# A change to a kernel

A Trainium2 kernel in raw Bass. Each change is traced through the code before it is run; then its result is given, and at the end why.

## The inputs

From the reference program:

~~~python
D_MODEL = 2048
BATCH = 1
SEQ = 512
DEPTH = 2
CHUNK = 64
HEAD_DIM = 64
D_MIX = D_MODEL
A_HEADS = (D_MIX // 2) // HEAD_DIM
A_WIDTH = A_HEADS * HEAD_DIM
A_LEFT_CHUNKS = 8
A_BAND = (A_LEFT_CHUNKS + 1) * CHUNK
MAX_REL_DIST = 128
B_HEADS = (D_MIX - A_WIDTH) // HEAD_DIM
B_WIDTH = B_HEADS * HEAD_DIM
B_KV_HEADS = max(1, B_HEADS // 8)
B_KV_WIDTH = B_KV_HEADS * HEAD_DIM
B_WINDOW = 128
B_BAND_CHUNKS = max(1, B_WINDOW // CHUNK)
B_BAND = B_BAND_CHUNKS * CHUNK
ROPE_THETA = 10000.0
EPS = 1e-6
NEG = -1e30
COL_SIZES = [A_WIDTH, A_WIDTH, A_WIDTH, A_WIDTH, B_WIDTH, B_KV_WIDTH, B_KV_WIDTH, B_WIDTH]
D_IN = sum(COL_SIZES)
SPLITS = [int(v) for v in np.cumsum(COL_SIZES)[:-1]]
kernel_name = "hybrid_chunked_relbias_swa_sink_gated"
_drawn_inputs = setup_inputs
def setup_inputs(seed: int = 0) -> dict:
    key = jax.random.key(seed)
    ks = jax.random.split(key, 8)
    x = jax.random.normal(ks[0], (BATCH, SEQ, D_MODEL), jnp.float32)
    norm_g = 1.0 + 0.02 * jax.random.normal(ks[1], (DEPTH, D_MODEL), jnp.float32)
    w_in = jax.random.normal(ks[2], (DEPTH, D_MODEL, D_IN), jnp.float32) * (D_MODEL ** -0.5)
    a_rel_bias = 0.1 * jax.random.normal(ks[3], (DEPTH, A_HEADS, 2 * MAX_REL_DIST + 1), jnp.float32)
    b_sinks = 0.5 * jax.random.normal(ks[4], (DEPTH, B_HEADS), jnp.float32)
    w_out = jax.random.normal(ks[5], (DEPTH, D_MIX, D_MODEL), jnp.float32) * (D_MIX ** -0.5)
    final_norm_g = 1.0 + 0.02 * jax.random.normal(ks[6], (D_MODEL,), jnp.float32)
    return {"x": x, "norm_g": norm_g, "w_in": w_in, "a_rel_bias": a_rel_bias,
            "b_sinks": b_sinks, "w_out": w_out, "final_norm_g": final_norm_g}
def setup_inputs(seed=0):
    import zlib
    import numpy as np
    out = dict(_drawn_inputs(seed))
    spreads = {}
    factors = {'norm_g': 8.0, 'a_rel_bias': 8.0, 'b_sinks': 8.0, 'final_norm_g': 2.79}
    for name, (base, spread) in spreads.items():
        noise = np.random.default_rng([zlib.crc32(name.encode()), seed]).standard_normal(out[name].shape)
        drawn = base * np.exp(spread * noise) if base else spread * noise
        out[name] = __import__('jax').numpy.asarray(drawn.astype(out[name].dtype))
    for name, factor in factors.items():
        out[name] = (out[name] * factor).astype(out[name].dtype)
    return out
~~~

## The kernel

This version passes the check below. Parts that the changes do not touch are left out, as marked.

~~~python
from contextlib import ExitStack
import numpy as np
import concourse.bass as bass
from concourse import mybir
F32 = mybir.dt.float32
F32R = mybir.dt.float32r
ALU = mybir.AluOpType
ACT = mybir.ActivationFunctionType
P = 128
SEQ = 512
D_MODEL = 2048
DEPTH = 2
HEAD_DIM = 64
CHUNK = 64
# ... lines 15 to 17 left out
REL = 257
EPS = 1e-6
ROPE_THETA = 10000.0
SCALE = HEAD_DIM ** -0.5
NEG = -1e30
LOWEST = 3.0e38
KT = D_MODEL // P
QT = SEQ // P
PAIRS = A_WIDTH // P
PTS = 4
KC = KT // PTS
A_SLOTS = 4 * PAIRS
IN_TILES = (4 * A_WIDTH + 2 * B_WIDTH + 2 * KV_WIDTH) // P
OUT_TILES = D_MODEL // P
TILES = IN_TILES + OUT_TILES
W_PAD = 2
E_A = 8
E_B = 4
E_LAYER = PAIRS * (E_A + E_B)
V_LAYER = PAIRS + 1
ROPES = PAIRS + 1
ROWS_LAYER = 2 * (PAIRS - 1) * (PTS - 1)
PV_A = (6, 11)
PV_B = (5, 7)
TURN_A = tuple(range(2, 2 + E_A))
TURN_B = (2, 3, 5, 6)
# ... lines 44 to 49 stand in the diff
PT_B = 896
PT_COLS = 2 * PT_B
N_CONST = 5
def trunk(nc, xT, w, rb, sinks, gains, cos, sin, eye, flip, ext, xs, out):
    with ExitStack() as ctx:
# ... lines 55 to 58 left out
        def sem(name):
            return ctx.enter_context(nc.semaphore(name))
        act_hi = sb("act_hi", [P, KT, SEQ], F32R)
        act_lo = sb("act_lo", [P, KT, SEQ], F32R)
        xy = sb("xy", [P, KT, SEQ])
        w_raw = sb("w_raw", [P, 2, KT * P])
        w_hi = sb("w_hi", [P, 2, KT * P], F32R)
        w_lo = sb("w_lo", [P, 2, KT * P], F32R)
# ... lines 67 to 73 left out
        probs = sb("probs", [P, 2, SEQ])
        temp = sb("temp", [P, 7, SEQ])
        rstd = sb("rstd", [P, SEQ])
        r_cols = sb("r_cols", [P, QT])
        cos_sb = sb("cos_sb", [P, SEQ])
        sin_sb = sb("sin_sb", [P, SEQ])
        eye_sb = sb("eye_sb", [P, P])
        flip_sb = sb("flip_sb", [P, P])
        ones_sb = sb("ones_sb", [P, P])
        mask_b = sb("mask_b", [P, 192])
        gain_sb = sb("gain_sb", [P, (DEPTH + 1) * KT])
        nsink = sb("nsink", [P, DEPTH * 2 * PAIRS])
        psink = sb("psink", [P, DEPTH * 2 * PAIRS])
        psink_now = sb("psink_now", [P, 2])
        nsink_now = sb("nsink_now", [P, 2])
        eps_sb = sb("eps_sb", [P, 1])
        scrap = sb("scrap", [P, 2])
# ... lines 91 to 95 left out
        t_q, t_k, t_sw, t_ot, t_gate, t_graw, t_cos = (temp[:, i, :] for i in range(7))
        t_v = t_q
        res = [t_q, t_k]
        sq = [t_sw, t_ot]
        acc = [t_graw, t_gate]
        ext_sb = temp[0:2 * PAIRS * DEPTH, 0:2, :].rearrange("p a b -> p (a b)")[:, 0:EXT]
# ... lines 102 to 104 left out
        ps_s = [bank("ps_s0"), bank("ps_s1")]
        ps_t = [bank("ps_t0"), bank("ps_t1")]
        ps_o = [bank("ps_o0"), bank("ps_o1")]
        const_in = sem("const_in")
        gains_in = sem("gains_in")
        const_set = sem("const_set")
        rb_in = sem("rb_in")
        ext_made = sem("ext_made")
# ... lines 113 to 119 stand in the diff
        h_lo_done = sem("h_lo_done")
        w_hi_done = sem("w_hi_done")
        w_lo_done = sem("w_lo_done")
        proj_done = sem("proj_done")
        rows_done = sem("rows_done")
# ... lines 125 to 131 stand in the diff
        sqrt_done = sem("sqrt_done")
        root_done = sem("root_done")
        spread_done = sem("spread_done")
# ... lines 135 to 137 left out
        q_hi_done = sem("q_hi_done")
        q_done = sem("q_done")
        k_hi_done = sem("k_hi_done")
        k_done = sem("k_done")
# ... lines 142 to 161 left out
        y_hi_done = sem("y_hi_done")
        y_lo_done = [sem("y_lo_done0"), sem("y_lo_done1")]
        res_in = [sem("res_in0"), sem("res_in1")]
# ... lines 165 to 170 stand in the diff
        w_v = w.rearrange("n p c -> (n p) c")
        block = ctx.enter_context(nc.Block())
        def tile0(L):
# ... lines 174 to 182 left out
        def chunk(c):
            return slice(c * KC * P, (c + 1) * KC * P)
# ... lines 185 to 188 left out
        def xy_tile(j):
            if isinstance(j, int):
                return xy[:, j, :]
            return xy[:, bass.ds(j, 1), :].rearrange("p o s -> p (o s)")
        def turned_views(kind, pt, ps, e):
            if kind == "a":
                i = e % QT
                first = pt[:, i * P:(i + 1) * P]
                dst = bass.AP(tensor=first.tensor, offset=first.offset,
                              ap=[list(first.ap[0]), [PT_STEP, i + 1], [1, P]])
                return dst, ps[:, 0:(i + 1) * P].rearrange("p (k c) -> p k c", c=P)
            first = e // 2 * PT_B
# ... lines 201 to 208 stand in the diff
        def _(sp):
            def prefetch(T, s):
                sp.wait_ge(w_lo_done, T * PTS + (s + 1) * PTS)
                sp.dma_start(w_raw[:, s % 2, :], w_v[bass.ds(T * P + (s + 2) * P, P), :]).then_inc(w_in[s % 2], 16)
            def load_strips(L, a):
                pair = ext[bass.ds((L * PAIRS + a) * 2, 2), :]
                top = bass.AP(tensor=pair.tensor, offset=pair.offset, ap=[[1, 64], [EXT, 2], [1, SEQ]])
                end = bass.AP(tensor=pair.tensor, offset=pair.offset + 64, ap=[[1, 64], [EXT, 2], [1, SEQ - CHUNK]])
# ... lines 217 to 249 stand in the diff
                load_strips(L, 0)
                with sp.Fori(1, PAIRS) as u:
                    for s in range(4):
                        prefetch(T + u * 4, s)
                    load_strips(L, u)
                for s in range(4):
                    prefetch(T + A_SLOTS, s)
                with sp.Fori(1, PAIRS) as u:
# ... lines 258 to 264 stand in the diff
                    prefetch(T + IN_TILES, s)
# ... lines 266 to 281 stand in the diff
                wh = w_hi[:, n % 2, k * P:(k + 1) * P]
                wl = w_lo[:, n % 2, k * P:(k + 1) * P]
# ... lines 284 to 295 stand in the diff
                    mm = product(ps[:, :], s, k, k == 0, last)
                    if last:
                        mm.then_inc(proj_done, 1)
                if count:
                    mm.then_inc(rows_done, 1)
            def wait_bank(T, s):
                pe.wait_ge(proj_free, T + (s - 1))
            def turn_v(v):
                pe.wait_ge(proj_free, v)
                for t in range(QT):
                    mm = pe.transpose(ps_o[0][:, t * P:(t + 1) * P], t_v[:, t * P:(t + 1) * P], eye_sb[:, :])
                mm.then_inc(v_turned, 1)
            def scores_a(g, v, e0, e):
                h, i = divmod(e, QT)
                if e == 0:
                    pe.wait_ge(q_done, g + 1)
                    pe.wait_ge(k_done, v + 1)
# ... lines 313 to 315 left out
                dst = ps_s[e % 2][:, 0:n]
                qs = q_st[:, h, i * P:(i + 1) * P]
                pe.matmul(dst, qs, k_hi2[:, h, 0:n], start=True, stop=False)
                pe.matmul(dst, qs, k_lo2[:, h, 0:n], start=False, stop=True).then_inc(s_done, 1)
            def turn_a(e0, e):
# ... lines 321 to 327 left out
                mm.then_inc(turned, 1)
# ... lines 329 to 405 left out
            def mean_square(L):
                for src, ready, count in ((acc[1], acc_done[1], L * (KT // 2 - 1) + (KT // 2 - 1)),
                                          (acc[0], acc_done[0], L * (KT // 2) + KT // 2),
                                          (sq[1], sq_done, L * KT + KT)):
                    pe.wait_ge(ready, count)
                    for t in range(QT):
                        mm = pe.matmul(ps_s[0][:, t:t + 1], src[:, t * P:(t + 1) * P], ones_sb[:, 0:1],
                                       start=src is acc[1] and t == 0, stop=src is sq[1] and t == QT - 1,
                                       skip_group_check=True)
                mm.then_inc(ms_done, 1)
            def spread(L):
                pe.wait_ge(root_done, L + 1)
                for t in range(QT):
                    mm = pe.matmul(ps_s[1][:, t * P:(t + 1) * P], r_cols[:, t:t + 1].to_broadcast([P, P]), eye_sb[:, :],
                                   start=True, stop=True)
                mm.then_inc(spread_done, 1)
            pe.sem_inc(proj_done, 1)
            pe.sem_inc(rows_done, PTS - 1)
# ... lines 424 to 440 stand in the diff
                unit(T + (A_SLOTS + 4), 2, att_b(L, 0, 0), True)
                with pe.Fori(2, PAIRS // 2 + 1) as u:
                    unit(T + (u * 2 + (A_SLOTS + 2)), 2, att_b(L, u - 1, 0), False)
# ... lines 444 to 453 left out
                for pt in range(PTS):
                    attend(last_att, pt)
                    for k, part in passes[pt * n:(pt + 1) * n]:
                        if part == "hi":
                            if k % KC == 0:
                                pe.wait_ge(w_lo_done, O * PTS + (k // KC + 1))
# ... lines 460 to 462 left out
                        mm = pe.matmul(ps_proj[0][:, :], (w_lo if part == "lo of w" else w_hi)[:, 0, k * P:(k + 1) * P],
                                       (act_lo if part == "lo" else act_hi)[:, k, :],
                                       start=k == 0 and part == "hi", stop=False)
                mm.then_inc(part_done, 1)
# ... lines 467 to 470 left out
                for s in range(2):
                    project(O, s, PTS - 1, ks=[KT - 1], ready=y_ready if s == 0 else None)
                with pe.Fori(1, OUT_TILES // 2) as o:
                    for s in range(2):
                        pe.wait_ge(x_ready, L * KT + (o * 2 + (KT + s - 1)))
                        for pt in range(PTS):
                            project(O + o * 2, s, pt, count=s == 1 and pt < PTS - 1)
            mean_square(DEPTH)
            spread(DEPTH)
        @block.scalar
        def _(act):
            def copy(dst, src, scale=1.0):
                return nc.scalar.activation(dst, src, ACT.Copy, scale=scale)
            def split_w(T, s, c, part=None):
                if c == 0:
                    act.wait_ge(w_in[s % 2], T * 8 + ((s - s % 2) * 8 + 16))
                if part is not None and c == 0:
                    act.wait_ge(part_done, part + 1)
                if c == (0 if part is None else PTS - 1):
                    act.wait_ge(proj_done, T + s)
                copy(w_hi[:, s % 2, chunk(c)], w_raw[:, s % 2, chunk(c)]).then_inc(w_hi_done, 1)
            def hi_v_a(v):
                act.wait_ge(v_turned, v + 1)
                copy(v_st[:, 0:1024].rearrange("p (t r c) -> p t r c", t=QT, c=64)[:, :, 0::3, :],
                     ps_o[0][:, :].rearrange("p (t r c) -> p t r c", t=QT, c=64)).then_inc(v_hi_done, 1)
            def hi_v_b(v):
                act.wait_ge(v_turned, v + 1)
                for kv in range(2):
                    src = ps_o[0][:, :].rearrange("p (t r c) -> p t r c", t=QT, c=64)[:, :, kv, :]
                    copy(b_v[:, kv, :, 0:64], src)
                    last = copy(b_v[:, kv, :, 128:192], src)
                last.then_inc(v_hi_done, 1)
            def hi_q(src_ready, g, reverse):
                src_ready()
                for h in range(2):
                    rows = slice(64 * h, 64 * h + 64)
                    dst = q_st[rows, h, :].rearrange("p (t c) -> p t c", t=QT)
                    src = t_q[rows, :].rearrange("p (t c) -> p t c", t=QT)
                    last = copy(dst, src[:, :, ::-1] if reverse else src, scale=SCALE)
                last.then_inc(q_hi_done, 1)
            def hi_k(src_ready):
# ... lines 512 to 515 left out
                last.then_inc(k_hi_done, 1)
# ... lines 517 to 545 left out
            def half_out(g, h):
                act.wait_ge(o_done, g * 2 + (h + 1))
                copy(t_ot[64 * h:64 * h + 64, :], ps_o[h][64 - 64 * h:128 - 64 * h, :]).then_inc(o_half, 1)
# ... lines 549 to 551 left out
            def attend(att, p, other=lambda: None):
                kind, g, v, e0, kv = att
                steps, turn, pv = (E_A, TURN_A, PV_A) if kind == "a" else (E_B, TURN_B, PV_B)
# ... lines 555 to 562 left out
            def square(L, j, half, par):
                act.wait_ge(x_ready, L * KT + (j + 1))
                act.wait_ge(acc_done[par], L * (KT // 2 - par) + half)
                nc.scalar.activation(sq[par], xy_tile(j), ACT.Square).then_inc(sq_done, 1)
            def unit(T, L, slots, att, last, nxt, extra=()):
                for s in range(slots):
                    for pt in range(PTS):
# ... lines 570 to 575 left out
                        if p == 1 and att is not None:
                            gate(T, -4 if att[0] == "a" or last == "vb" else -1, att[1])
                        duties(T, L, p, nxt)
                        if p >= slots * PTS - len(extra):
                            extra[p - slots * PTS]()
# ... lines 581 to 589 stand in the diff
                        hi_q(lambda: act.wait_ge(rope_done, L * ROPES + 1), g, False)
                    if p == 14:
                        hi_k(lambda: act.wait_ge(rope_done, L * ROPES + 2))
                if kind == "b":
                    if p == 6:
                        hi_q(lambda: act.wait_ge(rope_done, v), g, False)
            def load_table(column):
                copy(scrap[:, column:column + 1], eps_sb[:, :])
            def root(L):
                act.wait_ge(ms_done, L + 1)
# ... lines 600 to 617 stand in the diff
                        act.wait_ge(proj_done, T + 1)
# ... lines 619 to 639 stand in the diff
                unit(T + (A_SLOTS + 4), L, 2, att_b(L, 0, 0), "vb", ("b", pair_b(L, 1), L * ROPES + 3))
                with act.Fori(2, PAIRS // 2 + 1) as u:
# ... lines 642 to 648 left out
                def hi_y(k):
                    if k % KC == 0 and k // KC < PTS - 1:
                        act.wait_ge(rows_done, L * ROWS_LAYER + (ROWS_LAYER // 2 + k // KC + 1))
                    if k == KT - KC:
                        act.wait_ge(proj_done, O + 1)
                    if k in (0, KT - 2, KT - 1):
                        act.wait_ge(y_done, pair_b(L, PAIRS - 1) + {0: -1, KT - 2: 0, KT - 1: 1}[k])
                    copy(act_hi[:, k, :], xy[:, k, :]).then_inc(y_hi_done, 1)
# ... lines 657 to 678 left out
                square(L + 1, 0, 0, 0)
                with act.Fori(1, OUT_TILES // 2) as o:
                    for s in range(2):
                        for pt in range(PTS):
# ... lines 683 to 690 stand in the diff
                if scale is None:
                    return nc.vector.tensor_tensor(dst, src, hi, ALU.subtract)
                return nc.vector.scalar_tensor_tensor(out=dst, in0=src, scalar=scale, in1=hi, op0=ALU.mult,
                                                      op1=ALU.subtract)
            def split_w(T, s, c):
# ... lines 696 to 701 stand in the diff
                                               op0=ALU.mult, op1=ALU.mult).then_inc(proj_free, 1)
            def swap(T, s, src):
                dve.wait_ge(proj_free, T + (s + 1))
                for r in range(4):
                    last = nc.vector.tensor_copy(t_sw[32 * r:32 * r + 32, :], src[32 * (r ^ 1):32 * (r ^ 1) + 32, :])
                last.then_inc(swapped, 1)
            def lo_q(g, reverse):
                dve.wait_ge(q_hi_done, g + 1)
                for h in range(2):
                    own, other = slice(64 * h, 64 * h + 64), slice(64 - 64 * h, 128 - 64 * h)
                    dst = q_st[other, h, :].rearrange("p (t c) -> p t c", t=QT)
                    hi = q_st[own, h, :].bitcast(F32).rearrange("p (t c) -> p t c", t=QT)
                    src = t_q[own, :].rearrange("p (t c) -> p t c", t=QT)
                    last = low(dst, src[:, :, ::-1] if reverse else src, hi, SCALE)
                last.then_inc(q_done, 1)
            def lo_k(v):
                dve.wait_ge(k_hi_done, v + 1)
                for h in range(2):
                    own = slice(64 * h, 64 * h + 64)
                    for half in range(2):
                        last = low(k_lo2[64 * half:64 * half + 64, h, :], t_k[own, :], k_hi2[own, h, :].bitcast(F32))
                last.then_inc(k_done, 1)
# ... lines 724 to 781 left out
            def gated(g, tile):
                dve.wait_ge(o_sum, g * 2 + 2)
                dve.wait_ge(gate_done, g + 1)
                nc.vector.tensor_tensor(xy_tile(tile), xy_tile(tile), t_gate, ALU.mult).then_inc(y_done, 1)
            def gate(g):
                dve.wait_ge(tanh_done, g + 1)
                nc.vector.scalar_tensor_tensor(out=t_gate, in0=t_gate, scalar=1.0, in1=t_graw, op0=ALU.add,
                                               op1=ALU.mult).then_inc(gate_done, 1)
            def take_sinks(L, b):
                col = (L * PAIRS + b) * 2
                nc.vector.tensor_copy(nsink_now[:, :], nsink[:, bass.ds(col, 2)]).then_inc(sink_copied, 1)
                nc.vector.tensor_copy(psink_now[:, :], psink[:, bass.ds(col, 2)]).then_inc(sink_copied, 1)
                dve.wait_ge(sink_copied, col + 2)
            def attend(att, p, L, ab, tile, other=lambda: None):
                kind, g, v, e0, kv = att
                steps, turn, pv = (E_A, TURN_A, PV_A) if kind == "a" else (E_B, TURN_B, PV_B)
# ... lines 798 to 810 left out
                if p < steps:
                    invert(kind, e0, p, (L * PAIRS + ab) * E_B)
            def duties(T, L, p, nxt):
                kind, g, v, b = nxt
# ... lines 815 to 828 stand in the diff
                        take(T, 1, t_q)
                        lo_q(g, True)
                    if p == 12:
                        take(T, 2, t_k)
# ... lines 833 to 870 left out
            def residual(L, j, half, par, n):
                dve.wait_ge(proj_done, n + 2)
                dve.wait_ge(res_in[par], (L * (OUT_TILES // 2) + half) * 16 + 16)
                nc.vector.tensor_tensor(xy_tile(j), ps_proj[par][:, :], res[par], ALU.add
                                        ).then_inc(x_ready, 1)
                dve.wait_ge(x_ready, L * KT + (KT + 1 + j))
                dve.sem_inc(proj_free, 1)
            def last_residual(L):
                dve.wait_ge(proj_done, tile0(L) + 1)
                dve.wait_ge(res_in[1], L * (OUT_TILES // 2 * 16))
                nc.vector.tensor_tensor(xy[:, KT - 1, :], ps_proj[1][:, :], res[1], ALU.add).then_inc(x_ready, 1)
                dve.wait_ge(x_ready, L * KT + KT)
                dve.sem_inc(proj_free, 1)
            def sum_odd(L, j, half, src=sq[1]):
                dve.wait_ge(sq_done, L * KT + (j + 1))
                if isinstance(half, int) and half == 0:
                    nc.vector.tensor_copy(acc[1], src).then_inc(acc_done[1], 1)
                else:
                    dve.wait_ge(acc_done[1], L * (KT // 2 - 1) + half)
                    nc.vector.tensor_tensor(acc[1], acc[1], src, ALU.add).then_inc(acc_done[1], 1)
            def invert_root(L):
                dve.wait_ge(sqrt_done, L + 1)
                nc.vector.reciprocal(r_cols[:, :], r_cols[:, :]).then_inc(root_done, 1)
            def take_rstd(L):
                dve.wait_ge(spread_done, L + 1)
                nc.vector.tensor_copy(rstd[:, :], ps_s[1][:, :]).then_inc(rstd_done, 1)
                dve.wait_ge(rstd_done, L + 1)
            nc.vector.memset(ones_sb[:, :], 1.0).then_inc(const_set, 1)
            nc.vector.memset(eps_sb[:, :], EPS).then_inc(const_set, 1)
# ... lines 900 to 903 left out
            nc.vector.memset(strips[64:P, :, SEQ - CHUNK:SEQ], NEG).then_inc(const_set, 1)
            with dve.Fori(0, DEPTH) as L:
                T = tile0(L)
# ... lines 907 to 941 stand in the diff
                     ("b0", pair_b(L, 0), L * V_LAYER + PAIRS, 0))
                dve.wait_ge(pads_zero, L + 1)
                carry_wait(dve)
# ... lines 945 to 953 left out
                def lo_y(k):
                    if k % 2:
                        dve.wait_ge(y_hi_done, L * KT + (k + 1))
                        low(act_lo[:, k, :], xy[:, k, :], act_hi[:, k, :].bitcast(F32)).then_inc(y_lo_done[1], 1)
# ... lines 958 to 977 left out
                for first in (True, False):
# ... lines 979 to 988 left out
                    else:
                        with dve.Fori(2, OUT_TILES // 2) as o:
                            body(o)
# ... lines 992 to 1011 stand in the diff
                pool.wait_ge(swapped, r + 1)
# ... lines 1013 to 1034 stand in the diff
                rope(B + 1, t_q, L * ROPES)
                rope(B + 2, t_k, L * ROPES + 1)
                pool.wait_ge(turned, step_b(L, 0))
                carry_wait(pool)
                for c in (0, 256):
                    last = nc.gpsimd.memset(probs[:, :, c:c + CHUNK], 0.0)
                last.then_inc(pads_zero, 1)
                with pool.Fori(1, PAIRS) as b:
                    rope(B + (b * 2 + 2), t_q, L * ROPES + (b + 1))
                for k in range(0, KT, 2):
                    pool.wait_ge(y_hi_done, L * KT + (k + 1))
                    nc.gpsimd.tensor_tensor(act_lo[:, k, :], xy[:, k, :], act_hi[:, k, :].bitcast(F32),
                                            ALU.subtract).then_inc(y_lo_done[0], 1)
# ... lines 1048 to 1053 stand in the diff
    ang = np.arange(SEQ, dtype=f32)[None, :] * inv[:, None]
    c, s = np.cos(ang).astype(f32), np.sin(ang).astype(f32)
    return np.concatenate([c, c, c, c]), np.concatenate([-s, s, -s, s])
# ... lines 1057 to 1069 left out
def kernel(**inputs):
    import concourse.bacc as bacc
    from concourse.bass_utils import run_bass_kernel_spmd
    x, w_in, w_out = inputs["x"], inputs["w_in"], inputs["w_out"]
    w = np.zeros((DEPTH * TILES + W_PAD, P, KT * P), w_in.dtype)
    for layer in range(DEPTH):
        for n in range(TILES):
            src = (w_in[layer][:, tile_columns()[n]:tile_columns()[n] + P] if n < IN_TILES
# ... lines 1078 to 1080 left out
    cos, sin = tables()
    arrays = {
# ... lines 1083 to 1089 left out
        "eye": np.eye(P, dtype=np.float32),
        "flip": np.ascontiguousarray(np.eye(P, dtype=np.float32)[::-1]),
    }
    nc = bacc.Bacc("TRN2", target_bir_lowering=False, num_devices=1)
# ... lines 1094 to 1100 stand in the diff
    return np.ascontiguousarray(r.results[0]["out"].T)[None]
~~~

## The check

Each version is built for the chip and then run in the instruction-level simulator with its race detector on. The run must end, and the outputs must be finite and agree with the reference within bounds. A version can fail by a data race, a semaphore race, a deadlock, NaN or inf, wrong values, a read of memory that it has not written, or a refusal by the build. The simulator fills memory that was never written with NaN and refuses most reads of bytes that still belong to an earlier tile.

## Change 1, to the kernel above

~~~diff
--- before.py
+++ after.py
@@ -44,6 +44,8 @@
 N_SET = 7
 X_TILES = (2, 2, 4, 4, 4)
 X_FIRST = tuple(sum(X_TILES[:c]) for c in range(len(X_TILES)))
+OUT_POOL = (0, 1, 2, 3, 4, 5)
+OUT_DVE = tuple(k for k in range(KT) if k not in OUT_POOL)
 OUT_KS = (range(0, 3), range(3, 6), range(6, 10), range(10, KT - 1))
 EXT = 640
 PT_STEP = 384
@@ -113,7 +115,7 @@
         ext_out = sem("ext_out")
         x_in = [sem(f"x_in{c}") for c in range(len(X_TILES))]
         w_in = [sem("w_in0"), sem("w_in1")]
-        w_first = [sem(f"w_first{c}") for c in range(PTS - 1)] + [w_in[0]]
+        w_first = [[sem(f"w_first{n}_{c}") for c in range(PTS - 1)] + [w_in[n % 2]] for n in range(3)]
         x_ready = sem("x_ready")
         x_stored = sem("x_stored")
         h_hi_done = sem("h_hi_done")
@@ -125,7 +127,6 @@
         part_done = sem("part_done")
         proj_free = sem("proj_free")
         sq_done = sem("sq_done")
-        sq_even_done = sem("sq_even_done")
         nsink_set = sem("nsink_set")
         acc_done = [sem("acc_done0"), sem("acc_done1")]
         ms_done = sem("ms_done")
@@ -165,6 +166,9 @@
         pads_zero = sem("pads_zero")
         sink_copied = sem("sink_copied")
         out_made = sem("out_made")
+        pool_made = sem("pool_made")
+        gained = sem("gained")
+        final_rstd = sem("final_rstd")
         carried = sem("carried")
         out_stored = sem("out_stored")
         xT_v = xT.rearrange("(k p) s -> p k s", p=P)
@@ -201,8 +205,12 @@
             if e % 2 == 0:
                 return pt[:, first:first + 384], ps[:, 0:384]
             return pt[:, first + 384:first + PT_B], ps[:, :]
-        def sq_odd(j):
-            return sq[1] if j % 4 == 3 else probs[:, 0, :]
+        def sq_first(j):
+            if j % 2:
+                return sq[1] if j % 4 == 3 else probs[:, 0, :]
+            return sq[0] if j % 4 == 2 else probs[:, 1, :]
+        def turn(n, c):
+            return c * 2 + n + 1
         def carry_wait(eng):
             eng.sem_inc(carried, 1)
         @block.sync
@@ -217,33 +225,47 @@
                 sp.dma_start(strips[0:64, :, :], top).then_inc(strips_in, 16)
                 sp.dma_start(strips[64:P, :, 0:SEQ - CHUNK], end).then_inc(strips_in, 16)
             def load_residual(L, j, par):
-                sp.dma_start(res[par], xs[bass.ds(L * (KT * P) + j * P, P), :]).then_inc(res_in[par], 16)
+                with sp.If(L < 1):
+                    rows = xT[j * P:(j + 1) * P, :] if isinstance(j, int) else xT[bass.ds(j * P, P), :]
+                    sp.dma_start(res[par], rows).then_inc(res_in[par], 16)
+                with sp.If(L > 0):
+                    sp.dma_start(res[par], xs[bass.ds(j * P, P), :]).then_inc(res_in[par], 16)
             def store_x(L, j):
                 with sp.If(L < DEPTH - 1):
                     sp.wait_ge(x_ready, L * KT + (j + (KT + 1)))
-                    sp.dma_start(xs[bass.ds(L * (KT * P) + (j + KT) * P, P), :], xy_tile(j)).then_inc(x_stored, 16)
-            sp.dma_start(w_raw[:, 0, chunk(0)], w[0][:, chunk(0)]).then_inc(w_first[0], 16)
+                    sp.dma_start(xs[bass.ds(j * P, P), :], xy_tile(j)).then_inc(x_stored, 16)
+            def load_chunk(n, c):
+                sp.dma_start(w_raw[:, n % 2, chunk(c)], w[n][:, chunk(c)]).then_inc(w_first[n][c], 16)
+            def load_x(c):
+                k, n = X_FIRST[c], X_TILES[c]
+                sp.dma_start(xy[:, k:k + n, :], xT_v[:, k:k + n, :]).then_inc(x_in[c], 16)
+            load_chunk(0, 0)
             sp.dma_start(gain_sb[:, :], gains).then_inc(gains_in, 16)
-            for c, (k, n) in enumerate(zip(X_FIRST, X_TILES)):
-                sp.dma_start(xy[:, k:k + n, :], xT_v[:, k:k + n, :]).then_inc(x_in[c], 16)
-                if c + 1 < PTS:
-                    sp.dma_start(w_raw[:, 0, chunk(c + 1)], w[0][:, chunk(c + 1)]).then_inc(w_first[c + 1], 16)
-            for c, n in enumerate(X_TILES):
-                if c == len(X_TILES) - 1:
-                    sp.dma_start(w_raw[:, 1, :], w[1]).then_inc(w_in[1], 16)
-                sp.wait_ge(x_in[c], 16)
-                sp.sem_inc(x_ready, n)
+            load_x(0)
+            load_x(1)
+            load_chunk(1, 0)
+            for c in range(1, PTS):
+                load_chunk(0, c)
+                load_x(c + 1)
+                load_chunk(1, c)
             sp.dma_start(ext_sb[:, EXT - REL:EXT], rb).then_inc(rb_in, 16)
             sink_rows = bass.AP(tensor=sinks.tensor, offset=sinks.offset, ap=[[0, P], [1, DEPTH * 2 * PAIRS]])
             sp.dma_start(psink[:, :], sink_rows).then_inc(const_in, 16)
-            for dst, src in ((cos_sb, cos), (sin_sb, sin), (eye_sb, eye), (flip_sb, flip)):
+            for dst, src in ((eye_sb, eye), (flip_sb, flip)):
+                sp.dma_start(dst[:, :], src).then_inc(const_in, 16)
+            for c, n in enumerate(X_TILES):
+                sp.wait_ge(x_in[c], 16)
+                sp.sem_inc(x_ready, n)
+            for c in range(PTS):
+                sp.wait_ge(w_lo_done, turn(0, c))
+                load_chunk(2, c)
+            for dst, src in ((cos_sb, cos), (sin_sb, sin)):
                 sp.dma_start(dst[:, :], src).then_inc(const_in, 16)
             with sp.Fori(0, DEPTH) as L:
                 T = tile0(L)
-                for s in range(2):
-                    prefetch(T, s)
-                with sp.If(L < 1):
-                    sp.dma_start(xs[0:D_MODEL, :], xT).then_inc(x_stored, 16)
+                with sp.If(L > 0):
+                    prefetch(T, 0)
+                prefetch(T, 1)
                 for s in range(2, 4):
                     prefetch(T, s)
                 sp.wait_ge(ext_out, 16)
@@ -258,7 +280,8 @@
                     for s in range(2):
                         prefetch(T + (u * 2 + (A_SLOTS + 2)), s)
                 sp.wait_ge(q_done, pair_b(L, PAIRS))
-                sp.wait_ge(x_stored, L * (16 * OUT_TILES) + 16)
+                with sp.If(L > 0):
+                    sp.wait_ge(x_stored, 16 * OUT_TILES)
                 for s in range(2):
                     load_residual(L, s, s)
                 for s in range(2):
@@ -266,16 +289,17 @@
                 with sp.Fori(1, OUT_TILES // 2) as o:
                     for s in range(2):
                         sp.wait_ge(x_ready, L * KT + (o * 2 + (s + KT - 1)))
+                        carry_wait(sp)
                         load_residual(L, o * 2 + s, s)
                         store_x(L, o * 2 + (s - 2))
                         prefetch(T + (o * 2 + IN_TILES), s)
                 for s in range(2):
                     store_x(L, OUT_TILES - 2 + s)
-            for k in range(KT):
-                sp.wait_ge(out_made, k + 1)
+            for n, k in enumerate(OUT_DVE):
+                sp.wait_ge(out_made, n + 1)
                 sp.dma_start(out[k * P:(k + 1) * P, :], xy[:, k, :]).then_inc(out_stored, 16)
             sp.wait_ge(out_stored, 16 * KT)
-            sp.wait_ge(x_stored, 16 + (DEPTH - 1) * 16 * OUT_TILES)
+            sp.wait_ge(x_stored, (DEPTH - 1) * 16 * OUT_TILES)
         @block.tensor
         def _(pe):
             def product(dst, n, k, start, stop):
@@ -284,12 +308,12 @@
                 pe.matmul(dst, wh, act_hi[:, k, :], start=start, stop=False)
                 pe.matmul(dst, wh, act_lo[:, k, :], start=False, stop=False)
                 return pe.matmul(dst, wl, act_hi[:, k, :], start=False, stop=stop)
-            def project(T, s, pt, ks=None, ready=None, ps=None, count=False):
+            def project(T, s, pt, ks=None, ready=None, ps=None, count=False, split=None):
                 ps = ps_proj[s % 2] if ps is None else ps
                 ks = range(pt * KC, (pt + 1) * KC) if ks is None else ks
                 for k in ks:
                     if k % KC == 0 or k == ks[0]:
-                        pe.wait_ge(w_lo_done, T * PTS + (s * PTS + k // KC + 1))
+                        pe.wait_ge(w_lo_done, T * PTS + (s * PTS + k // KC + 1) if split is None else split)
                     if ready is not None:
                         ready(k)
                     last = k == KT - 1
@@ -424,17 +448,25 @@
             pe.wait_ge(const_set, N_SET)
             with pe.Fori(0, DEPTH) as L:
                 T = tile0(L)
-                for s in range(4):
-                    if s == 3:
-                        wait_bank(T, s)
+                def h_ready(k):
+                    pe.wait_ge(h_lo_done, L * KT + (k + 1))
+                with pe.If(L < 1):
                     for pt in range(PTS):
-                        if s == 2 and pt == 1:
+                        project(T, 0, pt, ready=h_ready, split=turn(0, pt))
+                        project(T, 1, pt, ps=ps_o[1], split=turn(1, pt))
+                with pe.If(L > 0):
+                    for pt in range(PTS):
+                        project(T, 0, pt, ready=h_ready)
+                    for pt in range(PTS):
+                        project(T, 1, pt, ps=ps_o[1])
+                for s in (2, 3):
+                    for pt in range(PTS):
+                        project(T, s, pt, ps=ps_o[0] if s == 2 else None)
+                        if s == 2 and pt == PTS - 1:
+                            mean_square(L)
+                            pe.wait_ge(const_in, 16 * N_CONST)
+                        if s == 3 and pt == 0:
                             spread(L)
-                        project(T, s, pt, ready=(lambda k: pe.wait_ge(h_lo_done, L * KT + (k + 1))) if s == 0 else None,
-                                ps=ps_o[0] if s == 2 else None)
-                    if s == 1:
-                        mean_square(L)
-                        pe.wait_ge(const_in, 16 * N_CONST)
                 with pe.Fori(1, PAIRS) as u:
                     unit(T + u * 4, 4, att_a(L, u - 1), True)
                 unit(T + A_SLOTS, 4, att_a(L, PAIRS - 1), True)
@@ -581,9 +613,9 @@
             def duties(T, L, p, nxt):
                 kind, g, v = nxt
                 if kind in ("a", "a_first"):
-                    if p == (8 if kind == "a" else 10):
+                    if p == (8 if kind == "a" else 13):
                         hi_q(lambda: act.wait_ge(proj_free, T + 2), g, True)
-                    if p == 13:
+                    if p == (13 if kind == "a" else 14):
                         hi_k(lambda: act.wait_ge(proj_free, T + 3))
                 if kind == "b0":
                     if p == 10:
@@ -600,18 +632,28 @@
                 nc.scalar.activation(r_cols[:, :], ps_s[0][:, 0:QT], ACT.Sqrt, scale=1.0 / D_MODEL,
                                      bias=eps_sb[:, 0:1]).then_inc(sqrt_done, 1)
             act.wait_ge(const_set, N_SET)
+            def split_first(n, c):
+                act.wait_ge(w_first[n][c], 16)
+                copy(w_hi[:, n, chunk(c)], w_raw[:, n, chunk(c)]).then_inc(w_hi_done, 1)
+            def split_second(c):
+                act.wait_ge(w_first[2][c], 32 if c == PTS - 1 else 16)
+                copy(w_hi[:, 0, chunk(c)], w_raw[:, 0, chunk(c)]).then_inc(w_hi_done, 1)
+            def squares_first(js):
+                for j in js:
+                    if j >= 4:
+                        act.wait_ge(acc_done[j % 2], j // 2 - 1)
+                    nc.scalar.activation(sq_first(j), xy[:, j, :], ACT.Square).then_inc(sq_done, 1)
             load_table(0)
             act.wait_ge(gains_in, 16)
-            act.wait_ge(w_first[0], 16)
-            copy(w_hi[:, 0, chunk(0)], w_raw[:, 0, chunk(0)]).then_inc(w_hi_done, 1)
+            split_first(0, 0)
             with act.Fori(0, DEPTH) as L:
                 T = tile0(L)
                 load_table(1)
                 for k in range(KT):
                     if k > 0 and k % KC == 0:
                         with act.If(L < 1):
-                            act.wait_ge(w_first[k // KC], 16)
-                            copy(w_hi[:, 0, chunk(k // KC)], w_raw[:, 0, chunk(k // KC)]).then_inc(w_hi_done, 1)
+                            split_first(1, k // KC - 1)
+                            split_first(0, k // KC)
                     if k % KC == 0 and k // KC < PTS - 1:
                         act.wait_ge(rows_done, L * ROWS_LAYER + (k // KC + 1))
                     if k == KT - KC:
@@ -619,21 +661,26 @@
                     act.wait_ge(x_ready, L * KT + (k + 1))
                     nc.scalar.activation(act_hi[:, k, :], xy[:, k, :], ACT.Copy,
                                          scale=gain_sb[:, bass.ds(L * KT + k, 1)]).then_inc(h_hi_done, 1)
-                for s in range(4):
+                with act.If(L > 0):
+                    for pt in range(PTS):
+                        split_w(T, 1, pt)
+                    square(L, KT - 1, KT // 2 - 1, 1)
+                    for pt in range(PTS):
+                        split_w(T, 2, pt)
+                with act.If(L < 1):
+                    split_first(1, PTS - 1)
+                    squares_first(range(KT // 2))
+                    act.wait_ge(proj_done, 2)
+                    for c in range(PTS):
+                        split_second(c)
+                    squares_first(range(KT // 2, KT))
+                for s in (2, 3):
                     for pt in range(PTS):
                         p = s * PTS + pt
-                        if p == 2 * PTS:
+                        if p == 3 * PTS:
                             root(L)
+                        split_w(T, s + 1, pt)
                         duties(T, L, p, ("a_first", pair_a(L, 0), None))
-                        split_w(T, s + 1, pt)
-                    if s == 0:
-                        with act.If(L > 0):
-                            square(L, KT - 1, KT // 2 - 1, 1)
-                        with act.If(L < 1):
-                            for j in range(1, KT, 2):
-                                if j >= 5:
-                                    act.wait_ge(acc_done[1], j // 2 - 1)
-                                nc.scalar.activation(sq_odd(j), xy[:, j, :], ACT.Square).then_inc(sq_done, 2)
                 with act.Fori(1, PAIRS) as u:
                     unit(T + u * 4, L, 4, att_a(L, u - 1), "va", ("a", pair_a(L, u), None))
                 unit(T + A_SLOTS, L, 4, att_a(L, PAIRS - 1), "va", ("b0", pair_b(L, 0), None))
@@ -683,8 +730,17 @@
                             split_w(O + o * 2, s + 1, pt)
                             if pt == 0:
                                 square(L + 1, o * 2 + (s - 1), o + (s - 1), 1 - s)
+            for k in OUT_POOL:
+                nc.scalar.activation(xy[:, k, :], xy[:, k, :], ACT.Copy,
+                                     scale=gain_sb[:, DEPTH * KT + k:DEPTH * KT + k + 1]).then_inc(gained, 1)
+            nc.scalar.activation(scrap[:, 0:1], eps_sb[:, :], ACT.Sqrt)
             square(DEPTH, OUT_TILES - 1, OUT_TILES // 2 - 1, 1)
             root(DEPTH)
+            act.wait_ge(spread_done, DEPTH + 1)
+            copy(rstd[:, :], ps_s[1][:, :]).then_inc(final_rstd, 1)
+            for n, k in enumerate(OUT_POOL):
+                act.wait_ge(pool_made, n + 1)
+                act.dma_start(out[k * P:(k + 1) * P, :], xy[:, k, :]).then_inc(out_stored, 16)
         @block.vector
         def _(dve):
             def low(dst, src, hi, scale=None):
@@ -696,6 +752,12 @@
                 dve.wait_ge(w_hi_done, T * PTS + (s * PTS + c + 1))
                 low(w_lo[:, s % 2, chunk(c)], w_raw[:, s % 2, chunk(c)],
                     w_hi[:, s % 2, chunk(c)].bitcast(F32)).then_inc(w_lo_done, 1)
+            def split_first(n, c):
+                dve.wait_ge(w_hi_done, turn(n, c))
+                low(w_lo[:, n, chunk(c)], w_raw[:, n, chunk(c)], w_hi[:, n, chunk(c)].bitcast(F32)).then_inc(w_lo_done, 1)
+            def sums_first(js):
+                for j in js:
+                    sum_odd(0, j, j // 2, sq_first(j))
             def take(T, s, dst, scale=1.0, ps=None):
                 dve.wait_ge(proj_done, T + (s + 2))
                 nc.vector.scalar_tensor_tensor(out=dst, in0=(ps or ps_proj[s % 2])[:, :], scalar=scale, in1=rstd[:, :],
@@ -815,14 +877,14 @@
                 if p == PTS and kind in ("a", "b0"):
                     take(T, 0, t_graw, 0.5)
                 if kind == "a_first":
-                    if p == 9:
+                    if p == 13:
                         dve.wait_ge(ext_out, 16)
                         take(T, 0, t_graw, 0.5)
-                        take(T, 1, t_q)
+                        take(T, 1, t_q, ps=ps_o[1])
+                        take(T, 2, t_k, ps=ps_o[0])
+                    if p == 14:
                         lo_q(g, True)
-                    if p == 12:
-                        take(T, 2, t_k, ps=ps_o[0])
-                    if p == 13:
+                    if p == 15:
                         lo_k(v)
                 if kind == "a":
                     if p == 8:
@@ -907,35 +969,44 @@
                 for k in range(KT):
                     if k % KC == 0:
                         with dve.If(L < 1):
-                            split_w(0, 0, k // KC)
+                            if k > 0:
+                                split_first(1, k // KC - 1)
+                            split_first(0, k // KC)
                     if k == KT // 2:
                         with dve.If(L > 0):
                             last_residual(L)
                     dve.wait_ge(h_hi_done, L * KT + (k + 1))
                     low(act_lo[:, k, :], xy[:, k, :], act_hi[:, k, :].bitcast(F32),
                         gain_sb[:, bass.ds(L * KT + k, 1)]).then_inc(h_lo_done, 1)
-                for s in range(4):
+                with dve.If(L < 1):
+                    split_first(1, PTS - 1)
+                    dve.wait_ge(rb_in, 16)
+                    far = bass.AP(tensor=ext_sb.tensor, offset=ext_sb.offset + (EXT - REL),
+                                  ap=[list(ext_sb.ap[0]), [0, EXT - REL]])
+                    nc.vector.tensor_copy(ext_sb[:, 0:EXT - REL], far).then_inc(ext_made, 1)
+                    sums_first(range(1, KT // 2, 2))
+                with dve.If(L > 0):
+                    for pt in range(PTS):
+                        split_w(T, 1, pt)
+                for pt in range(PTS):
+                    split_w(T, 2, pt)
+                with dve.If(L < 1):
+                    sums_first(range(KT // 2 + 1, KT - 2, 2))
+                    dve.wait_ge(const_in, 16 * N_CONST)
+                    nc.vector.tensor_scalar(nsink[:, :], psink[:, :], -1.0, None, ALU.mult).then_inc(nsink_set, 1)
+                    dve.wait_ge(nsink_set, 1)
+                for s in (2, 3):
                     for pt in range(PTS):
                         p = s * PTS + pt
-                        if p == 8:
+                        if p == 3 * PTS:
                             invert_root(L)
-                        if p == 9:
+                        if p == 3 * PTS + 1:
                             take_rstd(L)
                         duties(T, L, p, ("a_first", pair_a(L, 0), L * V_LAYER, None))
                         split_w(T, s + 1, pt)
-                    if s == 0:
-                        with dve.If(L < 1):
-                            dve.wait_ge(rb_in, 16)
-                            far = bass.AP(tensor=ext_sb.tensor, offset=ext_sb.offset + (EXT - REL),
-                                          ap=[list(ext_sb.ap[0]), [0, EXT - REL]])
-                            nc.vector.tensor_copy(ext_sb[:, 0:EXT - REL], far).then_inc(ext_made, 1)
-                            dve.wait_ge(const_in, 16 * N_CONST)
-                            nc.vector.tensor_scalar(nsink[:, :], psink[:, :], -1.0, None, ALU.mult).then_inc(nsink_set, 1)
-                            dve.wait_ge(nsink_set, 1)
-                            for j in range(1, KT - 2, 2):
-                                sum_odd(0, j, j // 2, sq_odd(j))
-                dve.wait_ge(x_stored, L * (16 * OUT_TILES) + 16)
-                carry_wait(dve)
+                with dve.If(L > 0):
+                    dve.wait_ge(x_stored, 16 * OUT_TILES)
+                    carry_wait(dve)
                 with dve.Fori(1, PAIRS) as u:
                     unit(T + u * 4, L, 4, att_a(L, u - 1), u - 1, u - 1, "va", ("a", pair_a(L, u), L * V_LAYER + u, None))
                 unit(T + A_SLOTS, L, 4, att_a(L, PAIRS - 1), PAIRS - 1, PAIRS - 1, "va",
@@ -992,20 +1063,20 @@
             last_residual(DEPTH)
             invert_root(DEPTH)
             dve.wait_ge(spread_done, DEPTH + 1)
-            for k in range(KT):
+            for k in OUT_DVE:
                 nc.vector.scalar_tensor_tensor(out=xy[:, k, :], in0=xy[:, k, :],
                                                scalar=gain_sb[:, DEPTH * KT + k:DEPTH * KT + k + 1], in1=ps_s[1][:, :],
                                                op0=ALU.mult, op1=ALU.mult).then_inc(out_made, 1)
         @block.gpsimd
         def _(pool):
-            def sum_even(L, j, half):
+            def sum_even(L, j, half, src=sq[0]):
                 pool.wait_ge(sq_done, L * KT + (j + 1))
                 if isinstance(half, int) and half == 0:
                     carry_wait(pool)
-                    nc.gpsimd.tensor_copy(acc[0], sq[0]).then_inc(acc_done[0], 1)
+                    nc.gpsimd.tensor_copy(acc[0], src).then_inc(acc_done[0], 1)
                 else:
                     pool.wait_ge(acc_done[0], L * (KT // 2) + half)
-                    nc.gpsimd.tensor_tensor(acc[0], acc[0], sq[0], ALU.add).then_inc(acc_done[0], 1)
+                    nc.gpsimd.tensor_tensor(acc[0], acc[0], src, ALU.add).then_inc(acc_done[0], 1)
             def rope(n, src, r):
                 pool.wait_ge(proj_free, n + 1)
                 nc.gpsimd.tensor_tensor(t_cos, src, cos_sb[:, :], ALU.mult).then_inc(rope_cos, 1)
@@ -1013,22 +1084,10 @@
                 nc.gpsimd.tensor_tensor(t_sw, t_sw, sin_sb[:, :], ALU.mult).then_inc(rope_cos, 1)
                 pool.wait_ge(rope_cos, r * 2 + 2)
                 nc.gpsimd.tensor_tensor(src, t_cos, t_sw, ALU.add).then_inc(rope_done, 1)
-            for j in range(0, KT, 2):
-                if j in X_FIRST:
-                    pool.wait_ge(x_in[X_FIRST.index(j)], 16)
-                dst = acc[0] if j == 0 else sq[0]
-                if j >= 4:
-                    pool.wait_ge(acc_done[0], j // 2)
-                last = nc.gpsimd.tensor_tensor(dst, xy[:, j, :], xy[:, j, :], ALU.mult)
-                if j == 0:
-                    last.then_inc(acc_done[0], 1)
-                else:
-                    last.then_inc(sq_even_done, 1)
-                    pool.wait_ge(sq_even_done, j // 2)
-                    pool.wait_ge(acc_done[0], j // 2)
-                    nc.gpsimd.tensor_tensor(acc[0], acc[0], sq[0], ALU.add).then_inc(acc_done[0], 1)
             pool.wait_ge(ext_made, 1)
             pool.dma_start(ext, ext_sb[:, :]).then_inc(ext_out, 16)
+            for j in range(0, KT, 2):
+                sum_even(0, j, j // 2, sq_first(j))
             pool.wait_ge(const_in, 16 * N_CONST)
             with pool.Fori(0, DEPTH) as L:
                 B = tile0(L) + A_SLOTS
@@ -1048,6 +1107,10 @@
                 sum_even(L + 1, 0, 0)
                 with pool.Fori(1, OUT_TILES // 2) as o:
                     sum_even(L + 1, o * 2, o)
+            pool.wait_ge(gained, len(OUT_POOL))
+            pool.wait_ge(final_rstd, 1)
+            for k in OUT_POOL:
+                nc.gpsimd.tensor_tensor(xy[:, k, :], xy[:, k, :], rstd[:, :], ALU.mult).then_inc(pool_made, 1)
 def tables():
     f32 = np.float32
     inv = f32(1.0) / (f32(ROPE_THETA) ** (np.arange(0, HEAD_DIM, 2, dtype=f32) / f32(HEAD_DIM)))
@@ -1094,7 +1157,7 @@
     args = [nc.dram_tensor(name, a.shape, mybir.dt.from_np(a.dtype), kind="ExternalInput").ap()
             for name, a in arrays.items()]
     ext = nc.dram_tensor("ext", (DEPTH * 2 * PAIRS, EXT), F32, kind="Internal").ap()
-    xs = nc.dram_tensor("xs", ((DEPTH + 1) * D_MODEL, SEQ), F32, kind="Internal").ap()
+    xs = nc.dram_tensor("xs", (D_MODEL, SEQ), F32, kind="Internal").ap()
     out = nc.dram_tensor("out", (D_MODEL, SEQ), F32, kind="ExternalOutput").ap()
     trunk(nc, *args, ext, xs, out)
     r = run_bass_kernel_spmd(nc, [arrays], core_ids=[0])
~~~

### Trace

1. The diff, in order.
   - `OUT_POOL` is tiles 0..5 and `OUT_DVE` is 6..15.
   - `w_first` becomes three lists, ending in `w_in[n % 2]`; `sq_even_done` goes; `pool_made`, `gained` and `final_rstd` appear.
   - `sq_first` picks t_sw, t_ot, `probs[:,0]` or `probs[:,1]`; `turn(n,c)` is 2c+n+1.
   - SP: residuals come from `xT` in layer 0 and from a smaller `xs` in layer 1; the start loads are reordered; `out` is split.
   - PE: weight tiles 0 and 1 interleave in layer 0, tile 1 goes to `ps_o[1]`, and `wait_bank` goes for tile 3.
   - ACT: `split_first`, `split_second`, `squares_first`, and a final gain, rstd copy and stores.
   - DVE: matching splits and sums, later takes, ten final tiles.
   - Pool: sums even squares, and multiplies six final tiles.

2. Weight counts in layer 0. ACT splits (0,0), then at k=4 (1,0),(0,1), at k=8 (1,1),(0,2), at k=12 (1,2),(0,3), then (1,3). `w_hi_done` runs 1..8 exactly as `turn` gives: turn(1,0)=2, turn(0,1)=3, turn(0,3)=7, turn(1,3)=8. DVE uses the same order for `w_lo_done`. PE waits turn(0,pt), then turn(1,pt), so no increment is out of place.

3. Can tile 2 overwrite tile 0? SP reloads `w_raw[:,0,chunk(c)]` after `w_lo_done` >= turn(0,c), when both readers are through. ACT rewrites `w_hi[:,0]` after `act.wait_ge(proj_done, 2)`; the seed is 1, so 2 means tile 0 finished on PE. DVE waits for `w_hi_done` 9..12 before `w_lo`. `w_in[0]` receives 16 from (0,3), and the next 16 is issued after `w_lo_done` 7, so 16 and 32 are distinct. Tile 4 takes it to 48, and `split_w(T,4)` wants 32+16=48. `w_in[1]`: tile 1 gives 16, tile 3 gives 32, and s=3 wants 16+16=32. Closed.

4. Does the start order block? SP issues x, tiles 0 and 1, rb, sinks, eye and flip without a wait. Its `x_ready` increments are 2+2+4+4+4=16. It then waits `w_lo_done` 1,3,5,7, which need only loads already issued. cos and sin make five transfers on `const_in`, 80 = `16 * N_CONST`. DVE waits for that count after tile 2's split, PE after `mean_square`, Pool after its sums; none of them holds SP back. It runs.

5. Squares. j=0 and j=4 share `probs[:,1]`: j=4 waits `acc_done[0]` >= 1. j=5 waits `acc_done[1]` >= 1, j=6 waits `acc_done[0]` >= 2 before reusing t_sw, and j=15 waits `acc_done[1]` >= 6, the sum of j=11. `sq_done` now rises by 1 per tile to 16, and `sum_odd(0,13)` waits 14. Odd sums are 1,3,5,7,9,11,13: seven, as `mean_square` expects; even sums are eight. j=15 lands in `sq[1]`, which `mean_square` reads. Sums touch only acc (t_graw, t_gate), not t_q and t_k, where `ext_sb` lives.

6. Can ACT and DVE block each other there? ACT squares 0..7; DVE makes `ext_made` and then sums 1..7, and Pool passes `ext_made` and sums evens. ACT then waits for tile 0, splits tile 2 and squares 8..15. j=11 needs four odd sums, already made; j=13 needs the sum of 9, which DVE makes after splitting tile 2, whose `w_hi` parts ACT issued earlier. No cycle.

7. PSUM banks for the first four tiles: `ps_proj[0]`, `ps_o[1]`, `ps_o[0]`, `ps_proj[1]`. Is tile 3 safe without `wait_bank`? In layer 0 the bank is unused. In layer 1 its last reader is `last_residual(1)`, which DVE finishes before `h_lo_done` for k=8; PE's tile 0 waits for all sixteen h tiles first. `ps_o[1]` is free too, since layer 0's attention feeds the y tiles that were projected. Tile 4 waits `proj_free` >= T+3, after three takes.

8. Steps p=8..15. ACT at p=12 runs `root`, needing `ms_done`, which PE sends after tile 2. DVE at p=12 inverts; PE spreads after tile 3's pt=0, whose split was p=8. DVE at p=13 takes rstd, then tiles 0, 1, 2, giving `proj_free` T+3. ACT's `hi_q` at p=13 wants T+2, and `hi_k` at p=14 T+3. DVE's `lo_q` at 14 and `lo_k` at 15 follow; ACT's tile 4 split stands before each duty. `take` overwrites acc[0] only after `ms_done` through the rstd chain, and `ext_out` protects t_q and t_k.

9. DRAM. Layer 0 writes sixteen row tiles of `xs`, bringing `x_stored` to 256. Layer 1 loads after `sp.wait_ge(x_stored, 16 * OUT_TILES)`, and nothing writes `xs` then. DVE waits 256 before y replaces xy in layer 1. In layer 0 the readers of xy are h and the squares, both behind `mean_square`. The q_done wait now precedes an `If` with no `carry_wait`, unlike the loop. It is still an SP wait in program order before the load; the printed code also places `pool.wait_ge(const_in, ...)` directly before a `Fori`. No failure follows from these lines.

10. The end, Pool half. ACT scales xy 0..5 having waited on `x_ready` for each in its squares; their readers are ACT's own. Pool waits `gained` 6 and `final_rstd` 1, then `pool_made` releases each store. Pool operands are SBUF only. `out_stored` takes 10+6 transfers, 256 = 16*KT. Rstd's old readers lie far behind `spread_done` 3.

11. The end, bank `ps_s[1]`. ACT runs `copy(rstd[:, :], ps_s[1][:, :])` after `spread_done` >= 3, and DVE reads `in1=ps_s[1][:, :]` ten times after the same value. Is anything between them? No: both can start together on one bank and all four quadrants. The Trainium skill's PSUM page says ScalarE and VectorE reads of one bank and quadrant at once collide, reads against reads included. The bytes are only read, so a detector that compares data accesses finds no conflict; one that models banks would report it. The printed lines do not show which is applied.

12. Build. About eight more semaphores stay small against the 256 on the core, of which some are reserved, no SBUF tensor is added, and ACT issuing plain DMAs is legal HWDGE work.

13. Weighing: counts, reuse and queue order close everywhere. The riskiest new access is ACT's read of `ps_s[1]` beside DVE's; as data it closes because neither writes and PE's write is behind `spread_done`. A bank conflict remains the one possible fault. A pass is the more likely forecast.

Verdict before the run: it passes the check (chance of passing: 69 in 100).

### Result

The version failed with a data race.

~~~text
RaceCondition: Single-core race (core 0)
WRITE(temp) without proper synchronization with prior op READ(temp) which is DVE instruction #56, but this WRITE is only synchronized with DVE instructions through #54.
Prior Instruction I-4373 : DVE TensorScalarPtr wait:S[q_hi_done]>=R[DVE_tmp_4080] out=[dt.float32r@q_st_set+65536:[[1024, 64], [1, 512]]] in=[dt.float32@temp_set+127:[[3584, 64], [128, 4], [-1, 128]], 0.125, dt.float32@q_st_set:[[1024, 64], [1, 512]]] op0=AluOpType.mult reverse0=False op1=AluOpType.subtract reverse1=False apply_transpose=False is_tensor_scalar_addr=False is_scalar_tensor_tensor=True is_tensor_tensor_scan=False negate_second_output=False 
Current Instruction I-4410 : DVE TensorScalarPtr wait:S[proj_done]>=R[DVE_tmp_4407] out=[dt.float32@temp_set:[[3584, 128], [1, 512]]] in=[dt.float32@ps_proj1_set:[[512, 128], [1, 512]], 1, dt.float32@rstd_set:[[512, 128], [1, 512]]] op0=AluOpType.mult reverse0=False op1=AluOpType.mult reverse1=False apply_transpose=False is_tensor_scalar_addr=False is_scalar_tensor_tensor=True is_tensor_tensor_scan=False negate_second_output=False  update:S[proj_free]++1
~~~

## Trying a fix

The prior READ, DVE #56, is `lo_q` for h=0, reading `t_q` reversed at temp+127. The current WRITE puts `ps_proj1` into temp+0, which is `t_q` and also `t_v`; it is likely the take of tile 3 as V, in a left-out line. DVE's latest view of its own progress comes from `lo_k`: it waits `k_hi_done`, and `hi_k` waits `proj_free` T+3, raised by the take of tile 2. Before the change that take followed `lo_q`. Now all three takes stand at p=13, so the chain ends at #54, with the p=13 split as #55 and `lo_q` after it. Moving the tile 2 take to p=13 set this off. A repair must put `lo_q` inside the observed prefix; taking tile 2 after `lo_q` restores that without another wait.

~~~diff
--- before.py
+++ after.py
@@ -882,7 +882,7 @@
                         take(T, 0, t_graw, 0.5)
                         take(T, 1, t_q, ps=ps_o[1])
-                        take(T, 2, t_k, ps=ps_o[0])
                     if p == 14:
                         lo_q(g, True)
+                        take(T, 2, t_k, ps=ps_o[0])
                     if p == 15:
                         lo_k(v)
~~~

`proj_free` T+3 now follows both reads in `lo_q`, so `hi_k` and `k_hi_done` carry them to DVE before V overwrites `t_q`. ACT's `hi_q` needs only T+2, and its `hi_k` at p=14 waits on a take needing only the p=13 `hi_q`, so no cycle appears. Counts are unchanged. Hidden faults remain possible: SP's `q_done` wait before an `If` without `carry_wait`, and the shared reads of `ps_s[1]`. A pass is somewhat more likely. Chance of passing: 70 in 100.

The patched version failed with a data race.

~~~text
PsumBankConflict: PSUM bank conflict (core 0): Activation READ(ps_s1) and the earlier DVE READ(ps_s1) both use PSUM bank 3, partitions 0-31, and nothing orders them: the earlier instruction is DVE instruction #2105 and engine Activation is only synchronized with DVE instructions through #2095. Two engines may not access one 2048-byte PSUM bank within the same 32-partition quadrant at the same time, reads included and whether or not their bytes overlap (here partitions 0-127 on DVE and 0-127 on Activation): the bank is one single-ported RAM per partition and the hardware does not arbitrate. On trn2 the NEFF runs to completion and NRT reports TRAINIUM_NC_ERROR_TYPE_PSUM_COLLISION (NRT_EXEC_COMPLETED_WITH_ERR, code 1004), a colliding read can return corrupted data and a colliding Activation or DVE write is mostly dropped; measured for every pairing of a PE write, an Activation read or write and a DVE read or write in one block, clean across quadrants and across banks. Order the two with a semaphore wait, or put them on different banks. (neuron-cc's scheduler fences such pairs, in a pass
~~~

### A second try, on top of the first

The race on `temp` is gone; a fault that it hid now shows, the one step 11 described. After `spread_done` 3, ACT's `copy(rstd[:, :], ps_s[1][:, :])` and DVE's reads of `in1=ps_s[1][:, :]` are both free to start. The message names bank 3: DVE's read is #2105, and Activation knows DVE only through #2095. The change's new ACT copy set this off. One side can wait for the other. ACT already raises `final_rstd` when its copy completes, so a DVE wait for 1 before its loop puts all ten reads behind it, with no new semaphore. The message is cut at the end. ACT's other printed read near the end, `ps_s[0]` in `root`, has no printed DVE partner.

~~~diff
--- before.py
+++ after.py
@@ -1064,4 +1064,5 @@
             invert_root(DEPTH)
             dve.wait_ge(spread_done, DEPTH + 1)
+            dve.wait_ge(final_rstd, 1)
             for k in OUT_DVE:
                 nc.vector.scalar_tensor_tensor(out=xy[:, k, :], in0=xy[:, k, :],
~~~

ACT reads the bank once, and its increment is attached to that copy; DVE then starts its ten reads, so the two no longer overlap. The copy needs only `spread_done`, already fed by DVE's `invert_root`, so no cycle forms. `final_rstd` rises once and serves Pool as well. The run had reached the final tiles, so few accesses remain unchecked, among them Pool's multiplies and the output stores, besides the values. A pass is likely. Chance of passing: 90 in 100.

The patched version passed the check.

The runs confirm both orders in the simulator; the patched version was not run on a chip. Each patch removes the fault reported before it. DVE's ten final tiles now start after ACT's copy. The first try blames "Moving the tile 2 take to p=13", yet `lo_q` itself moved from p=9 to p=14. "needing only the p=13 `hi_q`" also omits the take's `proj_done` wait. Its V take was a guess.

## Why change 1 failed

Before the change a second chain covered `lo_q` as well. The V take waits on `proj_done`, tile 3's projection needs that tile's `w_lo_done`, and DVE posts those at p=8..11. `lo_q` ran at p=9, ahead of that step's `split_w`; at p=14 it is past the root of this chain too.

The first rule is the message's: the checker wants a semaphore chain or an explicit drain even between two DVE instructions whose accesses conflict. The skill's PSUM page calls the Vector queue strict FIFO, and its Vector page describes a pipe flush after each op, though it adds that a next op which is not held starts earlier. With several DVE instructions between read and write, a chip would likely be unharmed (not run).

The second rule is the one that step 11 cites: two engines may not access one bank and quadrant at once, reads included. Before the change DVE alone read the final `ps_s[1]`.

The trace in hindsight. Step 8 went wrong. It followed "`lo_q` at 14 and `lo_k` at 15" for its producers, and stopped there. It never asked which semaphore tells DVE that `lo_q`'s reads of `t_q` are complete before the next take into the same bytes, given `t_v = t_q`. Order on the DVE queue was taken as enough. The printed kernel also waits on DVE's own semaphores, as in `dve.wait_ge(sink_copied, col + 2)`.

Step 11 found the ACT and DVE reads of `ps_s[1]` and left open whether the checker models banks. The second run shows that it does. Step 13 counted a pass more likely although the page cited in step 11 already calls that a collision. Its "counts, reuse and queue order close everywhere" was false as well, since the reuse of `t_q` was not closed. For the same reason its "A bank conflict remains the one possible fault" was false.

Step 9's doubt about the missing `carry_wait` did no harm in this check: the patched version passed without it.

To carry over. When a reader of a reused buffer moves later on its engine, find the semaphore chain that tells the next writer, even on that engine, that the read completed, and check whether the increment at its root still comes after the read. When a second engine starts to read a PSUM bank in a quadrant that another engine reads, order it against those reads too.
